# A change to a kernel

A Trainium2 kernel in raw Bass. Each change is traced through the code before it is run; then its result is given, and at the end why.

## The inputs

From the reference program:

~~~python
D_MODEL = 2048
BATCH = 1
SEQ = 256
DEPTH = 2
DEC_BATCH = 8
DEC_SEQ = 8
PAST_LEN = 2048
PAGE_SIZE = 128
N_MIXERS = 2
N_CONV_LAYERS = (DEPTH + 1) // 2
N_MLSTM_LAYERS = DEPTH // 2
CONV_WIDTH = 31
CONV_STATE = CONV_WIDTH - 1
N_HEADS = 8
DV_HEAD = D_MODEL // N_HEADS
DQK_HEAD = DV_HEAD // 2
CHUNK = 64
D_FF = -(-8 * D_MODEL // (3 * 256)) * 256
RMS_EPS = 1e-6
LN_EPS = 1e-5
kernel_name = 'hybrid_conformer_conv_mlstm_decoder_step'
_drawn_inputs = setup_inputs
def setup_inputs(seed: int = 0) -> dict:
    key = jax.random.key(seed)
    ks = iter(jax.random.split(key, 40))
    def nrm(shape, scale):
        return scale * jax.random.normal(next(ks), shape, jnp.float32)
    D = D_MODEL
    NC, NM = N_CONV_LAYERS, N_MLSTM_LAYERS
    HK = N_HEADS * DQK_HEAD
    HV = N_HEADS * DV_HEAD
    return {
        'x_prompt': nrm((BATCH, SEQ, D), 1.0),
        'x_sample': nrm((DEC_BATCH, DEC_SEQ, D), 1.0),
        'cache_conv': nrm((NC, DEC_BATCH, CONV_STATE, D), 0.5),
        'state_C': nrm((NM, DEC_BATCH, N_HEADS, DQK_HEAD, DV_HEAD), 0.3),
        'state_n': nrm((NM, DEC_BATCH, N_HEADS, DQK_HEAD), 0.3),
        'state_m': nrm((NM, DEC_BATCH, N_HEADS), 0.5),
        'conv_w_pw1': nrm((NC, D, 2 * D), D ** -0.5),
        'conv_b_pw1': nrm((NC, 2 * D), 0.02),
        'conv_w_dw': nrm((NC, CONV_WIDTH, D), CONV_WIDTH ** -0.5),
        'conv_b_dw': nrm((NC, D), 0.02),
        'conv_ln_g': 1.0 + nrm((NC, D), 0.05),
        'conv_ln_b': nrm((NC, D), 0.02),
        'conv_w_pw2': nrm((NC, D, D), D ** -0.5),
        'conv_b_pw2': nrm((NC, D), 0.02),
        'mlstm_w_q': nrm((NM, D, HK), D ** -0.5),
        'mlstm_w_k': nrm((NM, D, HK), D ** -0.5),
        'mlstm_w_v': nrm((NM, D, HV), D ** -0.5),
        'mlstm_w_o': nrm((NM, D, HV), D ** -0.5),
        'mlstm_w_i': nrm((NM, D, N_HEADS), D ** -0.5),
        'mlstm_b_i': -3.0 + nrm((NM, N_HEADS), 0.1),
        'mlstm_w_f': nrm((NM, D, N_HEADS), D ** -0.5),
        'mlstm_b_f': 3.0 + nrm((NM, N_HEADS), 0.1),
        'mlstm_g_norm': 1.0 + nrm((NM, HV), 0.05),
        'mlstm_w_out': nrm((NM, HV, D), HV ** -0.5),
        'ffn_w_gate': nrm((DEPTH, D, D_FF), D ** -0.5),
        'ffn_w_up': nrm((DEPTH, D, D_FF), D ** -0.5),
        'ffn_w_down': nrm((DEPTH, D_FF, D), D_FF ** -0.5),
        'norm_mix_pre': 1.0 + nrm((DEPTH, D), 0.05),
        'norm_mix_post': 1.0 + nrm((DEPTH, D), 0.05),
        'norm_ffn_pre': 1.0 + nrm((DEPTH, D), 0.05),
        'norm_ffn_post': 1.0 + nrm((DEPTH, D), 0.05),
    }
def setup_inputs(seed=0):
    import zlib
    import numpy as np
    out = dict(_drawn_inputs(seed))
    spreads = {}
    factors = {}
    for name, (base, spread) in spreads.items():
        noise = np.random.default_rng([zlib.crc32(name.encode()), seed]).standard_normal(out[name].shape)
        drawn = base * np.exp(spread * noise) if base else spread * noise
        out[name] = __import__('jax').numpy.asarray(drawn.astype(out[name].dtype))
    for name, factor in factors.items():
        out[name] = (out[name] * factor).astype(out[name].dtype)
    return out
~~~

## The kernel

This version passes the check below. Parts that the changes do not touch are left out, as marked.

~~~python
from contextlib import ExitStack
import concourse.bass as bass
from concourse import mybir
ALU = mybir.AluOpType
ACT = mybir.ActivationFunctionType
F32 = mybir.dt.float32
F32R = mybir.dt.float32r
P = 128
BIG = -1.0e30
AHEAD = 3
SLOTS = 4
BANKS = 4
# ... lines 13 to 28 left out
def trunk_kernel(
    nc: bass.Bass,
    x_prompt: bass.AP, x_sample: bass.AP, cache_conv: bass.AP, state_C: bass.AP, state_n: bass.AP,
    state_m: bass.AP, conv_w_pw1: bass.AP, conv_b_pw1: bass.AP, conv_w_dw: bass.AP,
    conv_b_dw: bass.AP, conv_ln_g: bass.AP, conv_ln_b: bass.AP, conv_w_pw2: bass.AP,
    conv_b_pw2: bass.AP, mlstm_w_q: bass.AP, mlstm_w_k: bass.AP, mlstm_w_v: bass.AP,
    mlstm_w_o: bass.AP, mlstm_w_i: bass.AP, mlstm_b_i: bass.AP, mlstm_w_f: bass.AP,
    mlstm_b_f: bass.AP, mlstm_g_norm: bass.AP, mlstm_w_out: bass.AP, ffn_w_gate: bass.AP,
    ffn_w_up: bass.AP, ffn_w_down: bass.AP, norm_mix_pre: bass.AP, norm_mix_post: bass.AP,
    norm_ffn_pre: bass.AP, norm_ffn_post: bass.AP,
    y_prompt: bass.AP, y_sample: bass.AP, conv_prompt: bass.AP, conv_sample: bass.AP,
    C_prompt: bass.AP, n_prompt: bass.AP, m_prompt: bass.AP,
    C_sample: bass.AP, n_sample: bass.AP, m_sample: bass.AP,
):
    _, TP, D = x_prompt.shape
    B, L, _ = x_sample.shape
    TS = B * L
    T = TP + TS
    C = D // P
    _, _, H, DK, DV = state_C.shape
# ... lines 49 to 71 left out
    with ctx:
        def sem(name):
            return ctx.enter_context(nc.semaphore(name))
        at = [(nc.sbuf_base + 63) // 64 * 64]
        def sb(name, shape, dt=F32, place=None):
            size = 4
            for n in shape[1:]:
                size *= n
            where = at[0] if place is None else place[0]
            nxt = (where + size + 31) // 32 * 32
            if place is None:
                at[0] = nxt
            else:
                place[0] = nxt
            return nc.alloc_sbuf_tensor_at(name, list(shape), dt, offset=where)
# ... lines 87 to 90 left out
        xg = sb("xg", [P, C, T], place=[at[0] - 2 * C * T * 4])
        assert at[0] % 32 == 0 and (C * T * 4) % 32 == 0
        branch_at = [at[0]]
# ... lines 94 to 99 left out
        diags_a = sb("diags_a", [P, 16, P], place=[hi_at + SLOTS * 1024 * 2])
        diags_b = sb("diags_b", [P, 16, P], place=[lo_at + SLOTS * 1024 * 2])
# ... lines 102 to 108 left out
        ident = sb("ident", [P, P])
        ones = sb("ones", [P, P])
        fold = sb("fold", [P, TS])
        eps = sb("eps", [P, 2])
        rx = sb("rx", [P, T])
        rp = sb("rp", [P, T])
        root = sb("root", [P, T])
# ... lines 116 to 119 left out
        acc2 = sb("acc2", [P, 2, T], place=[at[0] - 2 * T * 4])
# ... lines 121 to 127 left out
        mask_p = sb("mask_p", [P, TP])
        mask_s = sb("mask_s", [TS, TS])
# ... lines 130 to 132 left out
        u_smp = sb("u_smp", [P, C, B, TAIL + L], place=here)
        u_rows_at = here[0]
        cache_rows = sb("cache_rows", [B // 2 * TAIL, 2, D], place=here)
        u_spare = [u_rows_at]
        u_rows = sb("u_rows", [TS + TAIL, D], place=u_spare)
        u_new = sb("u_new", [P, C, TS + TAIL], place=u_spare)
        assert u_spare[0] <= here[0]
        u_prm_at = here[0]
        u_prm = sb("u_prm", [P, C, TAIL + TP], place=here)
        x_rows2 = sb("x_rows2", [TS, D], place=[u_prm_at])
        assert here[0] <= shared_end
        x_rows = sb("x_rows", [P, 2, D], place=[branch_at[0]])
        wdw_rows = sb("wdw_rows", [P, 4, P], place=here)
        assert here[0] <= shared_end
        spare = [xl_at]
        pair = lambda name, *shape: sb(name, [P, *shape], place=spare)
        WIN, LANES, WSLOTS = TAIL + L, TP // L + B, 3
# ... lines 150 to 155 stand in the diff
        qT = cell("qT", [P, T])
        kT = cell("kT", [P, T])
        vT = cell("vT", [P, 2, T])
        v_tok = cell("v_tok", [P, 3, DV + 1])
        kw = cell("kw", [P, 3, DK])
        kw_seq = cell("kw_seq", [TS, B, DK])
# ... lines 162 to 168 stand in the diff
        qn = cell("qn", [P, TS])
        g_state = cell("g_state", [P, B])
        hq = cell("hq", [P, 2, T])
        Cn_prm = cell("Cn_prm", [P, DV + B + 1])
        c_tok = cell("c_tok", [P, 3, H])
        gr_tok = cell("gr_tok", [P, 3, H])
        tC = cell("tC", [P, 2, T])
        n0T = cell("n0T", [P, B * H])
        n_new = cell("n_new", [P, B * H + H])
        assert here[0] <= shared_end, (here[0], shared_end)
        here = [shared_at]
        row = lambda name, n=T: sb(name, [H, n], place=here)
# ... lines 181 to 183 left out
        m_row = sb("m_row", [H, T], place=[tB_at])
        assert here[0] <= shared_at + C * T * 4
        here = [shared_at]
        y_rows = sb("y_rows", [P, 3, D], place=here)
        PS = ctx.enter_context(nc.psum_tensor("PS", [P, 8, 512], F32))
# ... lines 189 to 203 left out
        def vec(name, c, n=1):
            return vcol[:, bass.ds(c + v_at[name], n)]
        raw_in = [sem(f"raw_in{s}") for s in range(SLOTS)]
        hi_done, lo_done, units_used = sem("hi_done"), sem("lo_done"), sem("units_used")
        bank_done = sem("bank_done")
        banks_read = sem("banks_read")
        x_in = [sem("x_in0"), sem("x_in1")]
        vec_in, wdw_in, cache_in, gates_in, C0_in = (sem(n) for n in ("vec_in", "wdw_in", "cache_in", "gates_in", "C0_in"))
        consts_ready, vec_turned, vec_ready = sem("consts_ready"), sem("vec_turned"), sem("vec_ready")
        x_even = sem("x_even")
        x_turned, cache_turned, cache_ready = sem("x_turned"), sem("cache_turned"), sem("cache_ready")
        prep_scaled, prep_front, prep_act = sem("prep_scaled"), sem("prep_front"), sem("prep_act")
        prep_sq, prep_hi, prep_lo, prep_sum = sem("prep_sq"), sem("prep_hi"), sem("prep_lo"), sem("prep_sum")
        pair_sum = sem("pair_sum")
        stat_sum, stat_root, stat_inv, ln_step = sem("stat_sum"), sem("stat_root"), sem("stat_inv"), sem("ln_step")
        sums_clear = sem("sums_clear")
        br_out, br_sq, br_acc = sem("br_out"), sem("br_sq"), sem("br_acc")
        up_gate, up_silu, up_prod, up_hi, h_ready = (sem(n) for n in ("up_gate", "up_silu", "up_prod", "up_hi", "h_ready"))
        glu_in, glu_sig, u_laid, conv_step, conv_sq, conv_sum = (
            sem(n) for n in ("glu_in", "glu_sig", "u_laid", "conv_step", "conv_sq", "conv_sum"))
        diag_ready, tail_u, tail_mm, tail_step, tail_out = (
            sem(n) for n in ("diag_ready", "tail_u", "tail_mm", "tail_step", "tail_out"))
        mean_sum, mean_sq = sem("mean_sum"), sem("mean_sq")
        u_packed, u_turned, u_copied, u_out = sem("u_packed"), sem("u_turned"), sem("u_copied"), sem("u_out")
        gate_mm, row_dve, row_act, row_turned, row_cols, n0_turned = (
# ... lines 229 to 235 stand in the diff
        inter_done, inter_ready = sem("inter_done"), sem("inter_ready")
        hq_ready, hq_sq, hq_sum, hq_ln, hq_rs, hn_ready = (
            sem(n) for n in ("hq_ready", "hq_sq", "hq_sum", "hq_ln", "hq_rs", "hn_ready"))
        Cp_done, Cp_read, Cs_done, C_new, n_scaled, n_done = (
            sem(n) for n in ("Cp_done", "Cp_read", "Cs_done", "C_new", "n_scaled", "n_done"))
        o_gate = sem("o_gate")
        C_out, Cp_out, m_out, n_turned, n_copied, y_turned, y_copied, y_out, stored = (
            sem(n) for n in ("C_out", "Cp_out", "m_out", "n_turned", "n_copied", "y_turned", "y_copied", "y_out", "stored"))
        CACHE_TURNS = {2: [0], 3: [1], 4: [2, 3], 5: [4], 6: [5, 6], 7: [7]}
# ... lines 245 to 260 left out
        def tail_weights(j, slot):
            quads = raw[:, slot, :, :].rearrange("p k (r n) -> p (k r) n", r=2)
            w = conv_w_pw1[0].rearrange("(k p) n -> p k n", p=P)[:, 4 * (j % 4):4 * (j % 4) + 4, :]
            col = (C - 2 + j // 4) * P
            yield quads[:, :, 0:P], w[:, :, col:col + P]
            yield quads[:, :, P:2 * P], w[:, :, D + col:D + col + P]
# ... lines 267 to 270 left out
        def weight_dmas(p, g, j, slot):
# ... lines 272 to 274 left out
            if p.name == "pw1":
                w = rows2(conv_w_pw1[0], 2 * j)
                yield raw[:, slot, :, 0:half], w[:, :, bass.ds(g * half, half)]
                yield raw[:, slot, :, half:2 * half], w[:, :, bass.ds(g * half + D, half)]
            elif p.name[:2] == "up":
                l, s0 = int(p.name[2]), seg_of[p.name[3]] * P
                yield raw[:, slot, :, 0:half], rows2(ffn_w_gate[l], 2 * j)[:, :, bass.ds(g * half + s0, half)]
                yield raw[:, slot, :, half:2 * half], rows2(ffn_w_up[l], 2 * j)[:, :, bass.ds(g * half + s0, half)]
            elif p.name == "qkv":
                yield raw[:, slot, :, 0:P], rows2(mlstm_w_q[0], 2 * j)[:, :, bass.ds(g * P, P)]
                yield raw[:, slot, :, P:2 * P], rows2(mlstm_w_k[0], 2 * j)[:, :, bass.ds(g * P, P)]
                yield raw[:, slot, :, 2 * P:4 * P], rows2(mlstm_w_v[0], 2 * j)[:, :, bass.ds(g * DV, DV)]
            else:
                w, first = {"pw2": (conv_w_pw2[0], 0), "o": (mlstm_w_o[0], 0), "out": (mlstm_w_out[0], 0)}.get(
                    p.name) or (ffn_w_down[int(p.name[4])], seg_of[p.name[5]])
                w = rows2(w, first + 2 * j)[:, :, bass.ds(g * 512, 512)]
# ... lines 291 to 298 left out
        def _(sp):
# ... lines 300 to 313 left out
            for p in phases:
# ... lines 315 to 320 left out
                with sp.Fori(first, p.groups // per - (p.name == "pw1")) as it:
# ... lines 322 to 335 left out
        def _(pool):
            g = nc.gpsimd
            g.memset(ident[:, :], 0.0).then_inc(consts_ready, 1)
            pool.wait_ge(consts_ready, 1)
            g.affine_select(out=ident[:, :], in_=ident[:, :], compare_op=ALU.not_equal, fill=1.0, base=0,
                            pattern=[[-1, P]], channel_multiplier=1).then_inc(consts_ready, 1)
            g.memset(ones[:, :], 1.0).then_inc(consts_ready, 1)
# ... lines 343 to 354 left out
            pool.dma_start(conv_sample[0, :, 0:TAIL - L, :], cache_conv[0, :, L:TAIL, :]).then_inc(stored, 16)
# ... lines 356 to 364 left out
            g.memset(mask_p[:, :], 0.0)
            g.memset(mask_s[:, :], 0.0)
            g.memset(seg[:, :], 1.0).then_inc(masks_ready, 1)
            pool.wait_ge(masks_ready, 1)
            g.affine_select(out=mask_p[:, :], in_=mask_p[:, :], compare_op=ALU.is_ge, fill=BIG, base=0,
                            pattern=[[1, TP]], channel_multiplier=-1)
            g.affine_select(out=mask_s[:, :], in_=mask_s[:, :], compare_op=ALU.is_ge, fill=BIG, base=0,
                            pattern=[[1, TS]], channel_multiplier=-1)
            g.affine_select(out=seg[:, :], in_=seg[:, :], compare_op=ALU.is_ge, fill=0.0, base=0,
                            pattern=[[-L, B]], channel_multiplier=1).then_inc(masks_ready, 1)
            pool.wait_ge(masks_ready, 2)
            g.affine_select(out=mask_s[:, :], in_=mask_s[:, :], compare_op=ALU.is_ge, fill=BIG, base=0,
                            pattern=[[-L, B], [0, L]], channel_multiplier=1)
            last = g.affine_select(out=seg[:, :], in_=seg[:, :], compare_op=ALU.is_ge, fill=0.0, base=L - 1,
                                   pattern=[[L, B]], channel_multiplier=-1)
            last.then_inc(masks_ready, 1)
            pool.wait_ge(masks_ready, 3)
            g.tensor_copy(fold[0:TS, :], ident[0:TS, 0:TS]).then_inc(fold_ready, 1)
            pool.wait_ge(fold_ready, 1)
            g.tensor_copy(fold[TS:2 * TS, :], ident[TS:2 * TS, TS:2 * TS]).then_inc(fold_ready, 1)
# ... lines 385 to 396 left out
            for b in range(B):
                pool.dma_start(conv_sample[0, b, TAIL - L:TAIL, :], u_rows[b * L:(b + 1) * L, :]).then_inc(u_out, 16)
# ... lines 399 to 402 left out
            g.memset(v_tok[:, :, DV:DV + 1], 1.0)
            g.memset(keep_row[:, :], 1.0)
            g.memset(cut_row[:, :], 0.0).then_inc(masks_ready, 1)
            pool.wait_ge(masks_ready, 4)
            g.memset(keep_row[:, 0:1], 0.0)
            g.memset(keep_row[:, TP:T:L], 0.0)
            g.memset(cut_row[:, 0:1], BIG)
            g.memset(cut_row[:, TP:T:L], BIG).then_inc(masks_ready, 1)
            pool.wait_ge(row_dve, M_STEPS)
# ... lines 412 to 419 stand in the diff
                pool.wait_ge(Cp_out, h * 16 + 16)
# ... lines 421 to 427 stand in the diff
            pool.dma_start(n_sample[0].rearrange("b h k -> (b h) k"), vrows[0:B * H, 0, :]).then_inc(stored, 16)
            pool.dma_start(n_prompt[0].rearrange("b h k -> (b h) k"), vrows[B * H:B * H + H, 0, :]).then_inc(stored, 16)
            pool.wait_ge(Cp_out, 16 * H)
            pool.wait_ge(C_out, 16 * H)
            pool.wait_ge(m_out, 32)
            pool.wait_ge(u_out, 16 * (B + 1))
            pool.wait_ge(stored, 16 * 3)
        def window(p, w, split, before):
            fixed = isinstance(w, int)
# ... lines 437 to 455 left out
        def _(act):
# ... lines 457 to 482 left out
            def plain_out(p, local, group):
                wait_bank(act, p, local, BANKS - 1)
                b = bank_of(group)
                s.activation(branch[:, bass.ds(local * BANKS, BANKS), :], PS[:, bass.ds(b, BANKS), 0:T],
# ... lines 487 to 490 left out
            def up_second_half(e, chunk):
                act.wait_ge(up_prod, e + 1)
                s.activation(hh[:, bass.ds(chunk, 2), :], tB[:, :, :], ACT.Copy).then_inc(up_hi, 1)
# ... lines 494 to 501 left out
            def lay_window(c):
# ... lines 503 to 505 left out
                past = bass.AP(tensor=u_prm, offset=c * (TAIL + TP), ap=[[C * (TAIL + TP), P], [1, WIN], [L, TP // L]])
                s.activation(grid[:, :, 0:TP // L], past, ACT.Copy)
                s.activation(grid[:, :, TP // L:LANES], u_smp[:, c, :, :].rearrange("p b t -> p t b"),
# ... lines 509 to 513 left out
            def lay_diags():
                for i in range(2):
                    for d, j in tail_taps(i):
                        s.activation(diag(d), ident[:, :], ACT.Copy, scale=vec("w_dw", C - 2 + i + j * C)).then_inc(diag_ready, 1)
# ... lines 518 to 537 left out
            def prep(name, j):
# ... lines 539 to 548 left out
                elif name == "pw2":
# ... lines 550 to 552 left out
                    for i in range(2):
                        c = 2 * j + i
                        last = s.activation(sq[:, j % 2, i, :].rearrange("p (l t) -> p t l", t=L),
# ... lines 556 to 563 left out
            def preps(name, then=()):
                out = {j: [lambda j=j: prep(name, j)] for j in range(C // 2)}
                out[C // 2] = list(then)
                return out
            def stat_rx(k, group):
                b = BANKS * (group % 2)
                cut = 512 - T
                stat(k, (PS[:, b, T:512], root[:, 0:cut]), (PS[:, b + 1, T:2 * T - cut], root[:, cut:T]))
# ... lines 572 to 608 left out
            for b in range(B):
                s.activation(u_new[:, :, b * L:(b + 1) * L], u_smp[:, :, b, TAIL:TAIL + L], ACT.Copy)
# ... lines 611 to 616 left out
            s.activation(root[:, :], root[:, :], ACT.Sqrt, bias=eps[:, 1:2]).then_inc(stat_root, 1)
# ... lines 618 to 630 left out
            def ffn(l, k_stat, prev):
# ... lines 632 to 634 left out
                before[0] = [lambda: squares(prev, prev.groups - 1, a.group0 - 1),
                             lambda: stat(k_stat, (PS[:, bank, 0:T], root[:, :]))] + before[0]
                window(a, 0, split, before)
                for up, down, start in ((a, da, 0), (b, db, 0)):
# ... lines 639 to 650 left out
                    with act.Fori(1 if up is b else 2, up.groups - 1) as w:
# ... lines 652 to 660 left out
            def row_gates():
                act.wait_ge(row_dve, 4)
                s.activation(f_abs[:, :], f_abs[:, :], ACT.Exp, scale=-1.0).then_inc(row_act, 1)
                act.wait_ge(row_act, 1)
                s.activation(f_abs[:, :], f_abs[:, :], ACT.Ln, bias=1.0).then_inc(row_act, 1)
                act.wait_ge(row_dve, M_STEPS)
                s.activation(rows[:, T + TS:2 * T + TS], m_row[:, :], ACT.Exp, scale=-1.0)
                act.wait_ge(row_dve, M_STEPS + 3)
                s.activation(rows[:, T:T + TS], rows[:, T:T + TS], ACT.Exp)
                s.activation(gr_row[:, :], gr_row[:, :], ACT.Exp).then_inc(row_act, 1)
            def cell_top(h):
                act.wait_ge(decay_in, h + 1)
                s.activation(prob[:, :], prob[:, :], ACT.Exp)
                s.activation(prob_s[:, :], prob_s[:, :], ACT.Exp).then_inc(decay_exp, 1)
                act.wait_ge(kv_turned, h + 1)
                s.activation(v_tok[:, 0:2, 0:DV], PS[:, 5, :].rearrange("p (t v) -> p t v", t=2), ACT.Copy).then_inc(v_ready, 1)
            def cell_den(h):
# ... lines 678 to 680 left out
                s.activation(root[:, :], PS[:, 6, 0:T], ACT.Abs).then_inc(den_abs, 1)
                act.wait_ge(hq_ready, h + 1)
                s.activation(sq[:, 0, :, :], hq[:, :, :], ACT.Square).then_inc(hq_sq, 1)
            def cell_norm(h):
                act.wait_ge(hq_sum, h + 1)
                s.activation(root[:, :], PS[:, 6, 0:T], ACT.Ln, bias=eps[:, 0:1], scale=1.0 / DV).then_inc(hq_ln, 1)
                act.wait_ge(hq_ln, h + 1)
                s.activation(root[:, :], root[:, :], ACT.Exp, scale=-0.5).then_inc(hq_rs, 1)
# ... lines 689 to 694 left out
            before[0] = [lambda: squares(ph["down0b"], ph["down0b"].groups - 1, p.group0 - 1),
                         lambda: stat(5, (PS[:, bank, 0:T], root[:, :]))] + before[0]
# ... lines 697 to 725 left out
        def _(dve):
# ... lines 727 to 733 left out
            def fence():
                dve.wait_ge(lo_done, done[0])
# ... lines 736 to 753 left out
            def inverse(k, dst, src=None):
                dve.wait_ge(stat_root, ROOTS[k])
                v.reciprocal(dst[:, :], root[:, :]).then_inc(stat_inv, 1)
                dve.wait_ge(stat_inv, k)
            def up_part1(p, local):
# ... lines 759 to 761 left out
                v.tensor_tensor(tA[:, :, :], PS[:, bass.ds(b, 2), 0:T], wide(rx), ALU.mult).then_inc(up_gate, 1)
                wait_bank(dve, p, local, 3)
                v.tensor_tensor(tB[:, :, :], PS[:, bass.ds(b + 2, 2), 0:T], wide(rx), ALU.mult).then_inc(banks_read, 1)
# ... lines 765 to 772 left out
            def glu_in_part(local, group):
                b = bank_of(group)
                wait_bank(dve, ph["pw1"], local, 1)
                v.tensor_tensor(tA[:, :, :], PS[:, bass.ds(b, 2), 0:T], wide(rx), ALU.mult)
                wait_bank(dve, ph["pw1"], local, 3)
                v.tensor_tensor(tB[:, :, :], PS[:, bass.ds(b + 2, 2), 0:T], wide(rx), ALU.mult).then_inc(glu_in, 1)
            def glu_out_part(local):
                for i in range(2):
# ... lines 781 to 784 left out
                    last = v.scalar_tensor_tensor(
                        out=u_smp[:, c, :, TAIL:TAIL + L], in0=tA[:, i, TP:T].rearrange("p (b t) -> p b t", b=B),
# ... lines 787 to 804 left out
            def tail_glu_in(i):
                dve.wait_ge(units_used, UNSPLIT - 4 * (1 - i))
                v.tensor_tensor(tA[:, i, :], PS[:, BANKS + 2 * i, 0:T], rx[:, :], ALU.mult)
                v.tensor_tensor(tB[:, i, :], PS[:, BANKS + 2 * i + 1, 0:T], rx[:, :], ALU.mult).then_inc(glu_in, 1)
            def tail_glu_out(i):
# ... lines 810 to 813 left out
                last = v.scalar_tensor_tensor(
                    out=u_smp[:, c, :, TAIL:TAIL + L], in0=tA[:, i, TP:T].rearrange("p (b t) -> p b t", b=B),
# ... lines 816 to 863 left out
            def prep_front_part(name, j):
# ... lines 865 to 871 left out
                elif name in ("up0a", "qkv", "up1a", "end"):
                    post = {"up0a": "mix_post0", "qkv": "ffn_post0", "up1a": "mix_post1", "end": "ffn_post1"}[name]
                    k = posts.index(name)
                    for n in ((0, 1) if j == 0 else (j + 1,) if j + 1 < C // 2 else ()):
                        pair = slice(2 * n, 2 * n + 2)
                        v.tensor_tensor(branch[:, pair, :], branch[:, pair, :], wide(rp), ALU.mult).then_inc(prep_scaled, 1)
# ... lines 878 to 882 left out
                elif name == "pw2":
# ... lines 884 to 886 left out
                    v.tensor_tensor(branch[:, two, :], branch[:, two, :], wide(rp), ALU.mult).then_inc(prep_front, 1)
# ... lines 888 to 911 left out
            def preps(name, first=(), then=()):
# ... lines 913 to 921 left out
                out[n] = out.get(n, []) + list(then)
# ... lines 923 to 939 left out
            window(first, 0, split, preps("pw1", then=[zero_past, lambda: inverse(1, rx)]))
# ... lines 941 to 953 left out
            v.scalar_tensor_tensor(out=root[:, :], in0=PS[:, 3, 0:T], scalar=1.0 / D, in1=tA[:, 1, :],
                                   op0=ALU.mult, op1=ALU.subtract).then_inc(ln_step, LN_VAR - 1)
            less_mean(0)
            inverse(2, rp)
            before = preps("pw2", then=[lambda: clear_acc()])
# ... lines 959 to 964 left out
            def looped(p, make, start=1):
                with dve.Fori(start, p.groups - 1) as w:
# ... lines 967 to 972 left out
            def ffn(l, k_inv, prev):
                a, da, b, db = (ph[f"{n}{l}{s_}"] for s_ in "ab" for n in ("up", "down"))
                window(a, 0, split, preps(f"up{l}a", first=[lambda: add_squares(prev, prev.groups - 1),
                                                           lambda: inverse(k_inv, rp)]))
                for up, down in ((a, da), (b, db)):
# ... lines 978 to 985 left out
                    else:
# ... lines 987 to 990 left out
                        before[C // 4] = [lambda: inverse(k_inv + 1, rx), lambda: up_part1(a, 0)]
# ... lines 992 to 1004 left out
            def steps():
# ... lines 1006 to 1013 left out
                v.scalar_tensor_tensor(out=i_row[:, :], in0=PS[0:H, 6, 0:T], scalar=1.0, in1=rx[0:H, :], op0=ALU.mult, op1=ALU.mult)
                link(v.tensor_tensor(f_row[:, :], PS[f32, 6, 0:T], rx[f32, :], ALU.mult))
# ... lines 1016 to 1019 left out
                dve.wait_ge(row_act, 2)
# ... lines 1021 to 1024 left out
                v.tensor_scalar(rows[:, 0:TP], cum_row[:, 0:TP], 0.0, None, ALU.max)
                m0_wide = m0[:, :].rearrange("h (b t) -> h b t", t=1).broadcast_to([H, B, L])
                by_seq = lambda ap: ap.rearrange("h (b t) -> h b t", b=B)
                link(v.tensor_tensor(by_seq(rows[:, TP:T]), by_seq(cum_row[:, TP:T]), m0_wide, ALU.max))
                link(v.tensor_tensor(m_row[:, :], b_row[:, :], rows[:, 0:T], ALU.add))
                assert k[0] == M_STEPS, k[0]
                link(v.tensor_tensor(by_seq(rows[:, T:T + TS]), m0_wide, by_seq(rows[:, TP:T]), ALU.subtract))
                link(v.tensor_scalar(gr_row[:, 0:TP], c_row[:, 0:TP], rows[:, TP - 1:TP], None, ALU.subtract))
                m_last = rows[:, TP + L - 1:T:L].rearrange("h (b t) -> h b t", t=1).broadcast_to([H, B, L])
                link(v.tensor_tensor(by_seq(gr_row[:, TP:T]), by_seq(c_row[:, TP:T]), m_last, ALU.subtract))
                dve.wait_ge(row_turned, 1)
                cols = lambda r, k: PS[0:r, 5, k:k + 3 * H].rearrange("p (t h) -> p t h", t=3)
                for k0, dst in ((0, c_tok), (3 * H, gr_tok)):
                    v.tensor_copy(dst[:, 0:2, :], cols(P, k0)[:, 0:2, :])
                    v.tensor_copy(dst[0:TS, 2, :], cols(TS, k0)[:, 2, :])
                v.tensor_copy(n0T[:, :], PS[:, 5, 6 * H:6 * H + B * H]).then_inc(row_cols, 1)
                dve.wait_ge(row_cols, 1)
            def w_if_scale():
                dve.wait_ge(gates_in, 16 * 6)
# ... lines 1044 to 1052 stand in the diff
                                       op0=ALU.mult, op1=ALU.mult).then_inc(qkv_read, 1)
                wait_bank(dve, ph["qkv"], h, 1)
                v.tensor_tensor(kT[:, :], PS[:, 1, 0:T], rx[:, :], ALU.mult).then_inc(qkv_read, 1)
            def v_out(h):
                for i in range(2):
                    wait_bank(dve, ph["qkv"], h, 2 + i)
# ... lines 1059 to 1076 stand in the diff
                                n_head.rearrange("p (b t) -> p b t", t=1).broadcast_to([P, B, L]), ALU.mult).then_inc(qn_ready, 1)
                dve.wait_ge(kv_turned, h + 1)
                v.tensor_scalar(kw[0:TS, 2, :], PS[0:TS, 6, T + TS:T + TS + P], col(gr_tok, 2, TS), None, ALU.mult).then_inc(kw_ready, 1)
                for t in range(2):
                    v.tensor_scalar(kw[:, t, :], PS[:, 4, t * P:(t + 1) * P], col(gr_tok, t), None, ALU.mult)
                v.tensor_copy(v_tok[0:TS, 2, 0:DV], PS[0:TS, 4, 2 * P:4 * P]).then_inc(kw_ready, 1)
                dve.wait_ge(kw_ready, h * 2 + 2)
                v.tensor_tensor(kw_seq[:, :, :], kw[0:TS, 2, :].rearrange("s (a k) -> s a k", a=1).broadcast_to([TS, B, DK]),
                                seg[:, :].rearrange("s (b a) -> s b a", a=1).broadcast_to([TS, B, DK]), ALU.mult).then_inc(kw_seq_ready, 1)
                dve.wait_ge(decay_exp, h + 1)
                dve.wait_ge(scores, h + 1)
                v.tensor_tensor(prob[:, :], prob[:, :], PS[:, 7, 0:3 * P], ALU.mult)
# ... lines 1089 to 1095 stand in the diff
                dve.wait_ge(num_done, h + 1)
                v.tensor_tensor(hq[:, :, :], PS[:, 4:6, 0:T], wide(tC[:, 1, :]), ALU.mult).then_inc(hq_ready, 1)
            def cell_squares(h):
                dve.wait_ge(hq_sq, h + 1)
                v.tensor_tensor(sq[:, 1, 0, :], sq[:, 0, 0, :], sq[:, 0, 1, :], ALU.add).then_inc(hq_add, 1)
            def cell_norm(h):
                dve.wait_ge(hq_rs, h + 1)
                for i in range(2):
                    last = v.scalar_tensor_tensor(out=hn[:, h * 2 + i, :], in0=hq[:, i, :],
                                                  scalar=vec("g_mh", h * 2 + i), in1=root[:, :], op0=ALU.mult, op1=ALU.mult)
                last.then_inc(hn_ready, 1)
                n_head = lambda t: t[:, 0:B * H].rearrange("p (b h) -> p h b", b=B)[:, bass.ds(h, 1), :].rearrange("p h b -> p (h b)")
                v.tensor_tensor(tC[:, 0, 0:B], n_head(n0T), g_state[:, :], ALU.mult).then_inc(n_scaled, 1)
                dve.wait_ge(n_scaled, h + 1)
                dve.wait_ge(Cp_read, h + 1)
                v.tensor_tensor(n_head(n_new), tC[:, 0, 0:B], Cn_prm[:, DV + 1:DV + 1 + B], ALU.add)
                v.tensor_copy(n_new[:, bass.ds(h + B * H, 1)], Cn_prm[:, DV:DV + 1]).then_inc(n_done, 1)
            def cell_state(h, pair):
                dve.wait_ge(Cs_done, h * (B // 2) + (pair // 2 * 2 + 2))
                for i in range(2):
                    b = pair + B // 2 * i
                    v.scalar_tensor_tensor(out=C0[:, b, :], in0=C0[:, b, :], scalar=g_state[:, b:b + 1],
                                           in1=PS[:, 5 + 2 * i, pair % 2 * DV:(pair % 2 + 1) * DV], op0=ALU.mult, op1=ALU.add).then_inc(C_new, 1)
            def cell_before(h, last=False):
                return {1: [lambda: cell_top(h)], 3: [lambda: cell_den(h)],
# ... lines 1121 to 1129 stand in the diff
                done[0] = w * p.units + (p.unit0 + AHEAD - UNSPLIT)
                window(p, w, split, cell_before(w - 1))
            p = ph["o"]
            done[0] = p.unit0 + AHEAD - UNSPLIT
            window(p, 0, split, cell_before(H - 1, last=True))
            def o_out(local, group):
                four = slice(local * BANKS, (local + 1) * BANKS)
                wait_bank(dve, ph["o"], local, 3)
                b = bank_of(group) if local else 0
                v.tensor_tensor(branch[:, four, :], PS[:, b:b + BANKS, 0:T], wide(rx, BANKS), ALU.mult).then_inc(banks_read, 1)
# ... lines 1140 to 1144 left out
            window(p, 0, split, preps("out", first=[lambda: o_out(C // 4 - 1, p.group0 - 1)],
                                      then=[lambda: clear_acc()]))
# ... lines 1147 to 1153 left out
            inverse(9, rp)
# ... lines 1155 to 1157 left out
        def _(pe):
            mm, turn = nc.tensor.matmul, nc.tensor.transpose
            def unit(p, g_bank, j, slot, quad, n, rhs_hi, rhs_lo, free=None):
# ... lines 1161 to 1165 left out
                for m in range(BANKS):
# ... lines 1167 to 1170 left out
                    for kk in range(2):
                        k = 2 * j + kk
                        begin, end = k == 0, last_unit and kk == 1
                        if p is ph["pw1"]:
                            ins = mm(out, raw[:, slot, kk, cols], xg[:, k, :], start=begin, stop=end, skip_group_check=True)
                            continue
                        mm(out, hi[:, slot, kk, cols], rhs_hi[:, k, :], start=begin, stop=False, skip_group_check=True)
                        mm(out, hi[:, slot, kk, cols], rhs_lo[:, k, :], start=False, stop=False, skip_group_check=True)
                        ins = mm(out, lo[:, slot, kk, cols], rhs_hi[:, k, :], start=False, stop=end, skip_group_check=True)
# ... lines 1180 to 1182 left out
            def group(p, g, before=None, single=False, rep=0):
# ... lines 1184 to 1188 left out
                if single and not (p is ph["qkv"] and isinstance(g, int) and g == 0):
                    heads = g if p is ph["qkv"] else H
                    free = lambda m: (qkv_read, heads * 3 + (m - 2)) if m < BANKS - 1 else (banks_read, glob)
# ... lines 1192 to 1201 left out
            def phase(p, first=None, single=False):
# ... lines 1203 to 1206 left out
                with pe.Fori(start, p.groups) as g:
                    group(p, g, None, single)
            def sum_over_features(out, src, **kw_):
                return mm(out, ones[:, :], src, skip_group_check=True, **kw_)
# ... lines 1211 to 1232 left out
            def prep_windows(name, then=()):
                out = {j: [lambda j=j: wait_preps(name, j)] for j in range(C // 2)}
                out[C // 2] = list(then)
                return out
            pe.wait_ge(consts_ready, 5)
            def x_turn(c):
# ... lines 1239 to 1243 left out
                for t in range(2):
                    turn(PS[:, 4 + c % 2, t * P:(t + 1) * P], x_rows[:, t, cols], ident[:, :])
                turn(PS[:, 4 + c % 2, TP:T], x_rows2[:, cols], ident[0:TS, 0:TS]).then_inc(x_turned, 1)
            def wdw_turn():
                pe.wait_ge(wdw_in, 16 * 4)
                for k in range(4):
                    n = min(P, n_wdw - k * P)
                    ins = turn(PS[:, 7, k * P:k * P + n], wdw_rows[0:n, k, :], ident[0:n, 0:n])
# ... lines 1252 to 1255 left out
            for k in range(2):
                ins = turn(PS[:, 0, k * P:k * P + vec_rows[k]], vrows[0:vec_rows[k], k, :], ident[0:vec_rows[k], 0:vec_rows[k]])
            ins.then_inc(vec_turned, 1)
            def cache_turn(j):
# ... lines 1260 to 1266 left out
                for i in range(2):
                    c = 2 * j + i
                    for r in range(2):
                        ins = turn(PS[:, 6 + j % 2, (2 * i + r) * half:(2 * i + r + 1) * half], cache_rows[:, r, c * P:(c + 1) * P],
                                   ident[0:half, 0:half])
# ... lines 1272 to 1284 left out
            with pe.Fori(2, p.groups - 1) as g:
# ... lines 1286 to 1288 left out
            for j in range(p.units):
# ... lines 1290 to 1292 left out
                for m in range(2):
                    for kk in range(4):
                        k = 4 * (j % 4) + kk
                        ins = mm(PS[:, BANKS + 2 * half + m, 0:T], quads[:, kk, m * P:(m + 1) * P], xg[:, k, :],
                                 start=k == 0, stop=k == C - 1, skip_group_check=True)
# ... lines 1298 to 1303 left out
            for i in range(2):
                c = C - 2 + i
                pe.wait_ge(u_laid, c + 1)
                for d, j in tail_taps(i):
                    ins = mm(PS[:, i, 0:T], diag(d), u_win[:, c % WSLOTS, j * LANES:j * LANES + T],
                             start=j == W - PE_TAPS[i], stop=j == W - 1, skip_group_check=True)
# ... lines 1310 to 1323 left out
            for k in range(C // 4):
                for i in range(4):
                    ins = turn(PS[0:TS + TAIL, 4 + k, i * P:(i + 1) * P], u_new[:, 4 * k + i, :], ident[:, :])
# ... lines 1327 to 1329 left out
            with pe.Fori(1, p.groups) as g:
                group(p, g)
            def ffn(l, no):
# ... lines 1333 to 1336 left out
                with pe.Fori(2, a.groups) as g:
# ... lines 1338 to 1341 left out
                with pe.Fori(1, da.groups) as g:
                    group(da, g)
                phase(b_)
                with pe.Fori(0, db.groups // 2) as it:
# ... lines 1346 to 1350 left out
            def gates(j):
                if j == 0:
                    pe.wait_ge(w_if_ready, 2)
                for c in (2 * j, 2 * j + 1):
                    ins = mm(PS[0:40, 6, 0:T], w_if[:, c, :], x[:, c, :], start=(c == 0), stop=(c == C - 1), skip_group_check=True)
                if j == C // 2 - 1:
                    ins.then_inc(gate_mm, 1)
            def turn_rows():
                pe.wait_ge(fold_ready, 2)
                pe.wait_ge(row_act, 3)
                for k0, src in ((0, c_row), (3 * H, gr_row)):
                    for t in range(3):
                        n = P if t < 2 else TS
# ... lines 1364 to 1371 stand in the diff
                mm(PS[0:TS, 7, 3 * P:3 * P + TS], kT[:, TP:T], qT[:, TP:T], start=False, stop=True, skip_group_check=True).then_inc(scores, 1)
                for t in range(2):
                    turn(PS[:, 4, t * P:(t + 1) * P], kT[:, t * P:(t + 1) * P], ident[:, :])
                    for i in range(2):
                        if t and i:
                            pe.wait_ge(qw_ready, h + 1)
                        turn(PS[:, 5, (2 * t + i) * P:(2 * t + i + 1) * P], vT[:, i, t * P:(t + 1) * P], ident[:, :])
                for i in range(2):
                    turn(PS[0:TS, 4, (2 + i) * P:(3 + i) * P], vT[:, i, TP:T], ident[:, :])
                turn(PS[0:TS, 6, T + TS:T + TS + P], kT[:, TP:T], ident[:, :]).then_inc(kv_turned, 1)
            def cell_num(h):
                pe.wait_ge(prob_ready, h + 1)
                pe.wait_ge(kw_seq_ready, h + 1)
                pe.wait_ge(v_ready, h + 1)
                pe.wait_ge(qn_ready, h + 1)
                pe.wait_ge(C0_in, h * 16 + 16)
                def intra(bank, lhs):
                    mm(PS[:, bank, 0:TP], lhs(0, P), prob[:, 0:TP], start=True, stop=False, skip_group_check=True)
                    mm(PS[:, bank, P:TP], lhs(1, P), prob[:, TP:TP + P], start=False, stop=False, skip_group_check=True)
                    mm(PS[:, bank, TP:T], lhs(2, TS), prob_s[:, :], start=False, stop=False, skip_group_check=True)
                for b in range(B):
                    half = slice(b % 2 * TS, (b % 2 + 1) * TS)
# ... lines 1394 to 1400 stand in the diff
                intra(6, lambda t, n: ones[0:n, :])
                mm(PS[:, 6, TP:T], ones[:, :], qn[:, :], start=False, stop=True, skip_group_check=True).then_inc(den_done, 1)
                intra(5, lambda t, n: v_tok[0:n, t, half(1)])
                for i in range(2):
                    ins = mm(PS[:, 4 + i, TP:T], inter[:, half(i)], fold[:, :], start=False, stop=True,
                             skip_group_check=True)
                ins.then_inc(num_done, 1)
            def state_pair(h, pair):
                for i in range(2):
                    tokens = slice(i * TS // 2, (i + 1) * TS // 2)
                    ins = mm(PS[:, 5 + 2 * i, pair % 2 * DV:(pair % 2 + 1) * DV], kw_seq[tokens, pair + B // 2 * i, :],
                             v_tok[tokens, 2, 0:DV], start=pair % 2 == 0, stop=True, skip_group_check=True)
                ins.then_inc(Cs_done, 1)
            def cell_norm(h):
                pe.wait_ge(hq_add, h + 1)
                mm(PS[:, 6, 0:T], ones[:, :], sq[:, 1, 0, :], start=True, stop=True, skip_group_check=True).then_inc(hq_sum, 1)
                mm(PS[:, 4, 0:DV + 1], kw[:, 0, :], v_tok[:, 0, :], start=True, stop=False, skip_group_check=True)
                mm(PS[:, 4, 0:DV + 1], kw[:, 1, :], v_tok[:, 1, :], start=False, stop=True, skip_group_check=True)
                mm(PS[:, 4, DV + 1:DV + 1 + B], kw[0:TS, 2, :], seg[:, :], start=False, stop=True,
                   skip_group_check=True).then_inc(Cp_done, 1)
# ... lines 1421 to 1435 left out
            with pe.Fori(2, p.groups) as g:
# ... lines 1437 to 1441 left out
            turn(PS[0:B * H + H, 7, 0:P], n_new[:, :], ident[:, :]).then_inc(n_turned, 1)
            pe.wait_ge(n_copied, 1)
            with pe.Fori(1, o.groups) as g:
# ... lines 1445 to 1450 left out
            for k in range(C // 4):
                pe.wait_ge(prep_front, C // 2 * prep_no["end"] + 2 * k + 2)
                for t in range(3):
# ... lines 1454 to 1457 left out
                    for c in range(4):
                        ins = turn(PS[0:n, i % 8, c * P:(c + 1) * P], x[:, 4 * k + c, t * P:t * P + n], ident[:, :])
# ... lines 1460 to 1465 left out
def kernel(**inputs):
# ... lines 1467 to 1479 left out
    for name in _INS:
        a = np.ascontiguousarray(inputs[name])
        arrays[f"in_{name}"] = a
        args.append(nc.dram_tensor(f"in_{name}", a.shape, mybir.dt.from_np(a.dtype), kind="ExternalInput").ap())
    for name, shape in outs:
        args.append(nc.dram_tensor(f"out_{name}", shape, F32, kind="ExternalOutput").ap())
# ... lines 1486 to 1488 left out
~~~

## The check

Each version is built for the chip and then run in the instruction-level simulator with its race detector on. The run must end, and the outputs must be finite and agree with the reference within bounds. A version can fail by a data race, a semaphore race, a deadlock, NaN or inf, wrong values, a read of memory that it has not written, or a refusal by the build. The simulator fills memory that was never written with NaN and refuses most reads of bytes that still belong to an earlier tile. The race detector takes semaphore waits and drains, with what follows from them, as order. Queue order serves between TensorE's matmuls and transposes, except in the row-tile case below; on another engine it does not order a compute instruction's write after an earlier compute instruction's read, whatever the distance. It also counts as data races, when nothing orders them, two engines on one PSUM bank and 32-partition quadrant, reads included; two matmuls from different row tiles of one tiling mode into one bank and quadrant; and two Pool instructions in which different Q7 cores both read or both write the same 16 partitions, the cores being counted from each operand's start partition. A wait on an engine's compute instruction covers its earlier compute instructions. Most reads of SBUF or PSUM bytes last written under another tensor's name are refused, padding included.

## Change 1, to the kernel above

~~~diff
--- before.py
+++ after.py
@@ -150,6 +150,8 @@
         u_win = pair("u_win", WSLOTS, WIN * LANES)
         assert spare[0] <= xl_at + C * T * 4
         assert here[0] <= shared_end
+        tab = sb("tab", [P, 2, 2 * T + TS], place=[branch_at[0] + C // 2 * T * 4])
+        rows_out = nc.dram_tensor("rows_out", [H, 2 * T + TS], F32, kind="Internal").ap()
         here = [shared_at]
         cell = lambda name, shape: sb(name, shape, place=here)
         hn = cell("hn", [P, C, T])
@@ -162,7 +164,6 @@
         prob = cell("prob", [P, 3 * P])
         prob_s = cell("prob_s", [TS, TS])
         rows = cell("rows", [H, 2 * T + TS])
-        rows_h = cell("rows_h", [H, 2 * T + TS])
         C0 = cell("C0", [P, B, DV])
         qw_seq = cell("qw_seq", [P, B, TS])
         inter = cell("inter", [2 * TS, DV])
@@ -229,7 +230,7 @@
             sem(n) for n in ("gate_mm", "row_dve", "row_act", "row_turned", "row_cols", "n0_turned"))
         fold_ready, qkv_read, hq_add = sem("fold_ready"), sem("qkv_read"), sem("hq_add")
         masks_ready, w_if_ready = sem("masks_ready"), sem("w_if_ready")
-        head_rows, tables, scores, kv_turned = sem("head_rows"), sem("tables"), sem("scores"), sem("kv_turned")
+        tab_in, tab_out, scores, kv_turned = sem("tab_in"), sem("tab_out"), sem("scores"), sem("kv_turned")
         decay_in, decay_exp, qw_ready, qn_ready = sem("decay_in"), sem("decay_exp"), sem("qw_ready"), sem("qn_ready")
         kw_ready, kw_seq_ready, v_ready, prob_ready = sem("kw_ready"), sem("kw_seq_ready"), sem("v_ready"), sem("prob_ready")
         den_done, den_abs, den_max, den_inv, num_done = (sem(n) for n in ("den_done", "den_abs", "den_max", "den_inv", "num_done"))
@@ -412,8 +413,18 @@
             with nc.allow_non_contiguous_dma(reason="64 stabilisers"):
                 pool.dma_start(m_prompt.rearrange("l b h -> h (l b)"), m_row[:, TP - 1:TP]).then_inc(m_out, 16)
                 pool.dma_start(m_sample[0].rearrange("b h -> h b"), m_row[:, TP + L - 1:T:L]).then_inc(m_out, 16)
+            def table(h):
+                pool.dma_start(tab[:, h % 2, :], rows_out[h:h + 1, :].broadcast_to([P, 2 * T + TS])).then_inc(tab_in, 16)
+            pool.wait_ge(row_act, 3)
+            pool.dma_start(rows_out[:, :], rows[:, :]).then_inc(tab_out, 16)
+            pool.wait_ge(tab_out, 16)
+            table(0)
+            table(1)
             def states(h, last):
                 pool.wait_ge(C_new, h * B + B)
+                if h + 2 < H:
+                    pool.wait_ge(den_max, h + 1)
+                    table(h + 2)
                 pool.wait_ge(Cp_read, h + 1)
                 pool.dma_start(C_prompt[0, 0, bass.ds(h, 1), :, :].rearrange("h k v -> k (h v)"), Cn_prm[:, 0:DV]).then_inc(Cp_out, 16)
                 pool.dma_start(C_sample[0, :, bass.ds(h, 1), :, :].rearrange("b h k v -> k (b h) v"), C0[:, :, :]).then_inc(C_out, 16)
@@ -421,7 +432,7 @@
                 pool.wait_ge(C_out, h * 16 + 16)
                 if not last:
                     pool.dma_start(C0[:, :, :], state_C[0, :, bass.ds(h + 1, 1), :, :].rearrange("b h k v -> k (b h) v")).then_inc(C0_in, 16)
-            with pool.Fori(0, H - 1) as h:
+            for h in range(H - 1):
                 states(h, False)
             states(H - 1, True)
             pool.wait_ge(n_copied, 1)
@@ -1044,9 +1055,6 @@
                 g_pre = vcol[:, v_at["mix_pre1"]:v_at["mix_pre1"] + C].rearrange("p (c n) -> p c n", n=1).broadcast_to([P, C, 40])
                 v.tensor_tensor(w_if[:, :, :], w_if[:, :, :], g_pre, ALU.mult).then_inc(w_if_ready, 1)
             w_if_scale()
-            def head_out(h):
-                fence()
-                v.tensor_scalar(rows_h[:, :], rows[:, :], ident[0:H, bass.ds(h, 1)], None, ALU.mult).then_inc(head_rows, 1)
             def qk_out(h):
                 wait_bank(dve, ph["qkv"], h, 0)
                 v.scalar_tensor_tensor(out=qT[:, :], in0=PS[:, 0, 0:T], scalar=float(DK) ** -0.5, in1=rx[:, :],
@@ -1059,18 +1067,19 @@
                     v.tensor_tensor(vT[:, i, :], PS[:, 2 + i, 0:T], rx[:, :], ALU.mult).then_inc(
                         banks_read if i else qkv_read, 1)
             def cell_top(h):
-                dve.wait_ge(tables, h + 1)
+                dve.wait_ge(tab_in, h * 16 + 16)
+                t_h = tab[:, h % 2, :]
                 col = lambda t, n, r=P: t[0:r, n, bass.ds(h, 1)]
-                v.scalar_tensor_tensor(out=prob[:, 0:TP], in0=mask_p[:, :], scalar=col(c_tok, 0), in1=PS[:, 6, 0:TP],
+                v.scalar_tensor_tensor(out=prob[:, 0:TP], in0=mask_p[:, :], scalar=col(c_tok, 0), in1=t_h[:, 0:TP],
                                        op0=ALU.add, op1=ALU.subtract)
-                v.scalar_tensor_tensor(out=prob[:, TP:TP + P], in0=mask_p[:, 0:P], scalar=col(c_tok, 1), in1=PS[:, 6, P:TP],
+                v.scalar_tensor_tensor(out=prob[:, TP:TP + P], in0=mask_p[:, 0:P], scalar=col(c_tok, 1), in1=t_h[:, P:TP],
                                        op0=ALU.add, op1=ALU.subtract)
-                v.scalar_tensor_tensor(out=prob_s[:, :], in0=mask_s[:, :], scalar=col(c_tok, 2, TS), in1=PS[0:TS, 6, TP:T],
+                v.scalar_tensor_tensor(out=prob_s[:, :], in0=mask_s[:, :], scalar=col(c_tok, 2, TS), in1=t_h[0:TS, TP:T],
                                        op0=ALU.add, op1=ALU.subtract).then_inc(decay_in, 1)
-                v.tensor_copy(g_state[:, :], PS[:, 6, T + L - 1:T + TS:L])
+                v.tensor_copy(g_state[:, :], t_h[:, T + L - 1:T + TS:L])
                 by_seq = lambda ap: ap.rearrange("p (b t) -> p b t", b=B)
                 qw = bass.AP(tensor=qw_seq, offset=0, ap=[[B * TS, P], [TS + L, B], [1, L]])
-                v.tensor_tensor(qw, by_seq(qT[:, TP:T]), by_seq(PS[:, 6, T:T + TS]), ALU.mult).then_inc(qw_ready, 1)
+                v.tensor_tensor(qw, by_seq(qT[:, TP:T]), by_seq(t_h[:, T:T + TS]), ALU.mult).then_inc(qw_ready, 1)
                 dve.wait_ge(qw_ready, h + 1)
                 n_head = n0T[:, :].rearrange("p (b h) -> p h b", b=B)[:, bass.ds(h, 1), :].rearrange("p h b -> p (h b)")
                 v.tensor_tensor(by_seq(qn[:, :]), qw,
@@ -1089,7 +1098,7 @@
                 v.tensor_tensor(prob_s[:, :], prob_s[:, :], PS[0:TS, 7, 3 * P:3 * P + TS], ALU.mult).then_inc(prob_ready, 1)
             def cell_den(h):
                 dve.wait_ge(den_abs, h + 1)
-                v.tensor_tensor(tC[:, 0, :], root[:, :], PS[:, 7, 0:T], ALU.max).then_inc(den_max, 1)
+                v.tensor_tensor(tC[:, 0, :], root[:, :], tab[:, h % 2, T + TS:2 * T + TS], ALU.max).then_inc(den_max, 1)
                 dve.wait_ge(den_max, h + 1)
                 v.reciprocal(tC[:, 1, :], tC[:, 0, :]).then_inc(den_inv, 1)
                 dve.wait_ge(den_inv, h + 1)
@@ -1121,9 +1130,9 @@
                         4: [lambda: cell_squares(h), lambda: cell_state(h, 0), lambda: cell_state(h, 1)],
                         5: [lambda: cell_norm(h)], 6: [lambda: cell_state(h, 2)],
                         7: [lambda: cell_state(h, 3)] + ([] if last else [
-                            lambda: qk_out(h + 1), lambda: head_out(h + 1), lambda: v_out(h + 1)])}
+                            lambda: qk_out(h + 1), lambda: v_out(h + 1)])}
             before = preps("qkv", first=[lambda: add_branch(ph["down0b"], ph["down0b"].groups - 1, p.group0 - 1),
-                                         lambda: inverse(5, rp)], then=[lambda: inverse(6, rx), lambda: qk_out(0), lambda: v_out(0), steps, lambda: head_out(0)])
+                                         lambda: inverse(5, rp)], then=[lambda: inverse(6, rx), lambda: qk_out(0), lambda: v_out(0), steps] )
             window(p, 0, split, before)
             window(p, 1, split, cell_before(0))
             with dve.Fori(2, p.groups) as w:
@@ -1364,8 +1373,6 @@
                         turn(PS[0:n, 5, k0 + t * H:k0 + (t + 1) * H], src[:, t * P:t * P + n], ident[0:H, 0:H])
                 turn(PS[:, 5, 6 * H:6 * H + B * H], n0_rows[:, :], ident[0:B * H, 0:B * H]).then_inc(row_turned, 1)
             def cell_top(h):
-                pe.wait_ge(head_rows, h + 1)
-                mm(PS[:, 6, 0:T + TS], ones[0:H, :], rows_h[:, 0:T + TS], start=True, stop=True, skip_group_check=True).then_inc(tables, 1)
                 pe.wait_ge(banks_read, h + (ph["qkv"].group0 + 1))
                 mm(PS[:, 7, 0:TP], kT[:, 0:P], qT[:, 0:TP], start=True, stop=True, skip_group_check=True)
                 mm(PS[:, 7, TP:TP + P], kT[:, P:TP], qT[:, P:TP], start=False, stop=True, skip_group_check=True)
@@ -1394,7 +1401,6 @@
                     ins = mm(PS[half, 6, 0:DV], qw_seq[:, b, :], C0[:, b, :], start=(b < 2), stop=(b >= B - 2),
                              skip_group_check=True)
                 ins.then_inc(inter_done, 1)
-                mm(PS[:, 7, 0:T], ones[0:H, :], rows_h[:, T + TS:2 * T + TS], start=True, stop=True, skip_group_check=True)
                 half = lambda i: slice(i * P, (i + 1) * P)
                 intra(4, lambda t, n: v_tok[0:n, t, half(0)])
                 pe.wait_ge(inter_ready, h + 1)
~~~

### Trace

1. The diff, hunk by hunk.
- Allocation: `tab` [P, 2, 704] fp32 at `branch_at[0] + C // 2 * T * 4`, and an Internal DRAM tensor `rows_out` [8, 704].
- `rows_h` is removed.
- Semaphores `head_rows`, `tables` become `tab_in`, `tab_out`.
- Pool: stores `rows` to `rows_out`, then loads `table(0)` and `table(1)`. `states` issues `table(h + 2)`. The `Fori` becomes a Python loop.
- DVE: `head_out` is removed. `cell_top` reads `t_h` in place of PS bank 6. `cell_den` reads `tab` in place of PS bank 7. Two callback lists are edited.
- PE: the `head_rows` wait, the bank 6 table matmul and the bank 7 table matmul are removed.

2. Sizes. With T = 320 and TS = 64, one row is 704 floats, 2816 bytes, so both slots take 5632 bytes. The offset is 8 * 320 * 4 = 10240 bytes past `branch_at[0]`. A [P, C, T] buffer takes 20480 bytes, so if `branch` starts there, `tab` covers its chunks 8 to 12. The lines placing `branch` are left out. No bytes are added to the running allocation, and removing `rows_h` shrinks the cell area.

3. Does anything still use those bytes when `tab` is loaded? Pool waits `row_act` 3. ACT reaches that increment after `act.wait_ge(row_dve, M_STEPS + 3)`, and DVE reaches those steps after the qkv preps, which are queued before `steps`. Branch accesses of those preps are therefore behind the wait. Later, `o_out(local)` writes chunks 8 to 11 at local 2, after the window that holds `cell_before(H - 1, last=True)`. There, `cell_den(7)` waits `den_max` 8, which covers the last `tab` read. Each `tab` slot is filled under its own name first. This closes as far as the printed lines go.

4. Is `rows` complete when stored? `rows[:, 0:T]` comes from DVE before `M_STEPS`. `rows[:, T + TS:]` and `rows[:, T:T + TS]` come from ACT before the `gr_row` Exp that carries the third `row_act`. The wait on 3 covers all of them. Then `pool.wait_ge(tab_out, 16)` waits for one DMA alone on its semaphore, so `rows_out` has landed before either table reads it. This closes.

5. Is a slot refilled too early? `table(h + 2)` follows `pool.wait_ge(den_max, h + 1)`. `den_max` is incremented by the very instruction that reads `tab[:, h % 2, T + TS:...]`, and the `cell_top(h)` reads precede it on DVE. For h = 0 the wait is 1 and slot 0 is refilled; for h = 5 it is 6 and slot 1 receives table 7. For h = 6 and 7 nothing is issued. Eight loads bring `tab_in` to 128, which is the last wait, 7 * 16 + 16. No deadlock: `table(2)` is issued after `C_new` 8, which needs only head 0.

6. Does the wait on `tab_in` identify the load it needs? Pool issues `table(0)` then `table(1)` with no wait between. Both carry `.then_inc(tab_in, 16)`. DVE waits `dve.wait_ge(tab_in, h * 16 + 16)`, so at h = 0 it waits for 16. The Trainium skill's DMA page says that a DMA's 16 comes as separate engine completions, that two DMAs are unordered even on one queue, and that two in flight on one semaphore can fill each other's count. Eight increments from `table(0)` and eight from `table(1)` reach 16 with table 0 half landed. Could program order elsewhere separate them? Nothing DVE does before this wait is a condition for issuing `table(1)`; both are in flight together. The wait for 16 can be met by different increments.

7. Does it recur? At h = 1 the value is 32, and `table(2)` may be in flight after `den_max` 1 and `C_new` 8, while nothing made Pool wait for `table(1)`. DVE itself waited only for 16 before that. So the count is again ambiguous. Elsewhere, `C_out` and `Cp_out` are awaited one store at a time, `m_out` is awaited only at its total 32, and `raw_in` has one semaphore per slot.

8. Are the new operands legal? `prob` has `in0=mask_p` and `in1=t_h`, both SBUF from partition 0, with a [P, 1] scalar. `root` against `tab` also starts at partition 0 on both sides. The DMA source is a DRAM row broadcast, a repeated source, which the DMA page allows. A register index such as `h % 2` resembles `hn[:, h * 2 + i, :]`, already used with a loop value; how the builder lowers the modulus is not printed.

9. Waits that went with the removed matmuls. PE's `head_rows` wait placed `cell_top(0)` after all of `steps`, including DVE's copies from bank 5 ending in `row_cols`. What now orders PE's `turn(PS[:, 5, ...], vT...)` at h = 0 after those copies? `banks_read` for head 0 is raised by `v_out(0)`, which runs before `steps`. The `qw_ready` wait stands only before the fourth bank 5 turn. `turn_rows` waits `row_act` 3, which precedes the copies. The printed lines therefore show three bank 5 turns unordered with DVE reads of bank 5. A PE wait on `row_cols` may stand in the left-out lines around 1421 to 1435, so this remains possible, not certain.

10. The other banks. Bank 6 was read by `steps`, but PE's turn into it comes after the `qw_ready` wait, which DVE meets only after `steps`. For h ≥ 1, `banks_read` comes from `v_out(h)`, after `cell_norm(h - 1)` and `cell_state(h - 1, 6 // 2)`, so banks 4 to 7 are free of that head's reads.

11. Correction of the last argument in step 10: the final state call is `cell_state(h, 3)`, queued before `v_out(h + 1)`; the conclusion stands.

12. Do removed bank 7 contents matter? `state_pair` starts its bank with `start=pair % 2 == 0`, and the scores begin with `start=True`. No accumulation depended on the removed matmuls. The values in `tab` equal the former broadcast sums, so arithmetic is unchanged.

13. Weighing. The shared `tab_in` is ambiguous in the printed code for the very first head, on every schedule that leaves both loads in flight. The bank 5 conflict could be met slightly earlier but depends on unseen PE lines. The forecast is a semaphore race on `tab_in`, with the bank 5 data race second.

Verdict before the run: it fails with a semaphore race (chance of passing: 8 in 100).

### Result

The version failed with a semaphore race.

~~~text
SemaphoreRace: DVE (I-6696) waits for semaphore $172 tab_in >= 16, which can be met by Pool (I-2216) (incremented it to 16) and also by Pool (I-2217) (incremented it to 32): on hardware the wait may pass after either.
~~~

## Trying a fix

Step 6 found it: DVE (I-6696) is the `tab_in` >= 16 wait, Pool (I-2216) and (I-2217) are `table(0)` and `table(1)`. Each load must await its predecessor. Step 9's possible `row_cols` gap is closed too, and `g_state`'s rewrite after `cell_state` reads, which lost order with `head_rows` and `tables`, is mended.

~~~diff
--- before.py
+++ after.py
@@ -415,4 +415,6 @@
                 pool.dma_start(m_sample[0].rearrange("b h -> h b"), m_row[:, TP + L - 1:T:L]).then_inc(m_out, 16)
             def table(h):
+                if h > 0:
+                    pool.wait_ge(tab_in, h * 16)
                 pool.dma_start(tab[:, h % 2, :], rows_out[h:h + 1, :].broadcast_to([P, 2 * T + TS])).then_inc(tab_in, 16)
             pool.wait_ge(row_act, 3)
@@ -1077,5 +1079,4 @@
                 v.scalar_tensor_tensor(out=prob_s[:, :], in0=mask_s[:, :], scalar=col(c_tok, 2, TS), in1=t_h[0:TS, TP:T],
                                        op0=ALU.add, op1=ALU.subtract).then_inc(decay_in, 1)
-                v.tensor_copy(g_state[:, :], t_h[:, T + L - 1:T + TS:L])
                 by_seq = lambda ap: ap.rearrange("p (b t) -> p b t", b=B)
                 qw = bass.AP(tensor=qw_seq, offset=0, ap=[[B * TS, P], [TS + L, B], [1, L]])
@@ -1086,4 +1087,5 @@
                                 n_head.rearrange("p (b t) -> p b t", t=1).broadcast_to([P, B, L]), ALU.mult).then_inc(qn_ready, 1)
                 dve.wait_ge(kv_turned, h + 1)
+                v.tensor_copy(g_state[:, :], t_h[:, T + L - 1:T + TS:L])
                 v.tensor_scalar(kw[0:TS, 2, :], PS[0:TS, 6, T + TS:T + TS + P], col(gr_tok, 2, TS), None, ALU.mult).then_inc(kw_ready, 1)
                 for t in range(2):
@@ -1374,4 +1376,5 @@
                 turn(PS[:, 5, 6 * H:6 * H + B * H], n0_rows[:, :], ident[0:B * H, 0:B * H]).then_inc(row_turned, 1)
             def cell_top(h):
+                pe.wait_ge(row_cols, 1)
                 pe.wait_ge(banks_read, h + (ph["qkv"].group0 + 1))
                 mm(PS[:, 7, 0:TP], kT[:, 0:P], qT[:, 0:TP], start=True, stop=True, skip_group_check=True)
~~~

Every load after the first starts after all earlier `tab_in` increments, so no later one can fill DVE's count. `row_cols` 1 protects bank 5. The moved `g_state` copy follows `kv_turned`, behind `banks_read` from `v_out(h)` and hence the previous `cell_state` reads; `kw_ready` covers it before use. No wait closes a cycle in the printed order. The main risk is another order formerly supplied by `tables`, or a use of `branch` in left-out lines. Chance of passing: 76 in 100.

The patched version failed with a data race.

~~~text
RaceCondition: Single-core race (core 0)
READ(qT_95) without proper synchronization with prior op WRITE(qT_95) which is DVE instruction #1176, but this READ is only synchronized with DVE instructions through #1167.
Prior Instruction I-6763 : DVE TensorScalarPtr wait:S[bank_done]>=130 out=[dt.float32@qT_95_set:[[320, 128], [1, 320]]] in=[dt.float32@PS_set:[[4096, 128], [1, 320]], 0.08838834764831845, dt.float32@rx_67_set:[[320, 128], [1, 320]]] op0=AluOpType.mult reverse0=False op1=AluOpType.mult reverse1=False apply_transpose=False is_tensor_scalar_addr=False is_scalar_tensor_tensor=True is_tensor_tensor_scan=False negate_second_output=False  update:S[qkv_read]++1
[cut]
~~~

### A second try, on top of the first

The `tab_in` message is gone; the first patch fell short of restoring all the order that went with `tables`. I-6763 is DVE's `qk_out` write of `qT`, which raises `qkv_read`; the message is cut before it names the reader. The printed DVE reader is `qw` in `cell_top`. It knows DVE only through #1167, while the write is #1176. Formerly DVE waited `tables` h + 1, which PE raised after `head_rows` h + 1, and `head_out(h)` followed `qk_out(h)`. The `tab_in` wait that replaced it follows a DMA and knows nothing of that write. The repair needs a wait on a DVE increment after `qk_out(h)`. `banks_read`, raised in `v_out(h)` and already awaited by PE at this count, covers `qT`, `kT`, `vT` and the previous head's `cell_state` reads.

~~~diff
--- before.py
+++ after.py
@@ -1070,4 +1070,5 @@
                         banks_read if i else qkv_read, 1)
             def cell_top(h):
+                dve.wait_ge(banks_read, h + (ph["qkv"].group0 + 1))
                 dve.wait_ge(tab_in, h * 16 + 16)
                 t_h = tab[:, h % 2, :]
~~~

`v_out(h)` is queued before `cell_top(h)`, so the wait is met by DVE's own earlier instruction and cannot block. Its increment comes after the `qT` write, and the next one comes after this wait, so the count is not ambiguous. For head 0, `steps` ends with its own `row_cols` wait. What remains is an order that only PE's `tables` increment supplied, or a clash over `branch` bytes in left-out lines. Chance of passing: 80 in 100.

The patched version passed the check.

The pass confirms the `tab_in` and `qT` repairs in the check; the patched version was not run on a chip. It adds more order than needed: `banks_read` at the head of `cell_top` already follows the last `cell_state` reads, so moving the `g_state` copy is redundant. Try 1's "`row_cols` gap" guessed at left-out lines; that wait and the move were never tested alone. The overlap of `table(0)` with `table(1)` is given up. Try 1's "Each load must await its predecessor" is stricter than the rule: with one semaphore per slot the two loads could stay in flight together, since `table(h + 2)` is issued only after `den_max` h + 1, which DVE raises after its wait for the slot's earlier load. Try 2 also asks for more than needed: the `qkv_read` increment on the `qT` write itself would serve, as well as one after `qk_out(h)`.

## Why change 1 failed

The first deciding rule is in the Trainium skill's DMA page: a DMA's 16 is made of increments by engines that finish independently, so two DMAs in flight on one semaphore can fill each other's count. Before the change no DMA supplied these values; `tables` was raised once per head by a PE matmul.

The second rule is that the check did not take queue order on DVE as order between the `qT` write and its later read. A wait on the write's own increment, or on a later DVE one, gives that order, directly or through another engine. The `tables` wait gave that order for `qT` through `head_rows`; `tab_in` for head 1 follows `row_act` 3 and says nothing of `qk_out(1)`.

A chip would be exposed to the first fault too: eight increments from each load reach 16 with table 0 part landed, and DVE could then build `prob` from stale bytes. The skill page reports such stale reads on trn2; this kernel was not run there.

The trace in hindsight. The forecast was right. Step 6 decided it, and step 7 rightly carried it to head 1. One sentence of step 6 is false as written: both loads follow `row_act` 3, which needs the `row_dve` increments that DVE makes before its `tab_in` wait. Those increments come before both loads and do not separate them, so the conclusion stands. Step 3 leaned on the unprinted placement of `branch`, and step 9 on unprinted PE lines. Step 9 examined what PE lost with `head_rows`, but the trace did not ask what DVE lost with its `tables` wait; the second run showed that loss at `qT`. Step 9's bank 5 doubt is not settled by the printed lines; the patched version waits on `row_cols` there. Whether the `g_state` copy raced where the change left it was not run either, since both tries moved it.

To carry over. When a matmul result is replaced by prefetched DMAs into two slots, check that no later load on the same semaphore can be issued before the load that a wait counts has landed, and list what else the removed wait ordered, on its own engine too.
